# A change to a kernel

A Trainium2 kernel in Tile for eight cores. Each change is traced through the code before it is run; then its result is given, and at the end why.

## The inputs

From the reference program:

~~~python
D_MODEL = 1024
BATCH = 1
SEQ = 512
DEPTH = 2
GRID_W = 64
CTX_LEN = 256
N_MIXERS = 2
N_ATTN_LAYERS = (DEPTH + 1) // 2
N_SSM_LAYERS = DEPTH // 2
EPS = 1e-6
HEAD_DIM = 64
N_HEADS = D_MODEL // HEAD_DIM
N_KV_HEADS = N_HEADS // 4
Q_PER_KV = N_HEADS // N_KV_HEADS
Q_DIM = N_HEADS * HEAD_DIM
QKV_DIM = (N_HEADS + 2 * N_KV_HEADS) * HEAD_DIM
WINDOW = 128
BLOCK = 128
ROPE_FREQS = HEAD_DIM // 4
ROPE_BASE = 10000.0
D_INNER = 2 * D_MODEL
SSM_HEAD_DIM = 64
SSM_HEADS = D_INNER // SSM_HEAD_DIM
SSM_GROUPS = 8
HEADS_PER_GROUP = SSM_HEADS // SSM_GROUPS
D_STATE = 128
D_CONV = 3
CHUNK = 128
CONV_DIM = D_INNER + 2 * SSM_GROUPS * D_STATE
IN_PROJ_DIM = D_INNER + CONV_DIM + 2 * SSM_HEADS
D_FF = ((8 * D_MODEL // 3 + 255) // 256) * 256
kernel_name = "hybrid_swa_ssd_diffusion_trunk"
F32 = jnp.float32
~~~

The reference program's inputs, by name, type and shape, before any split over the cores:

~~~text
x: bfloat16 [1, 512, 1024]
c: bfloat16 [1, 1024]
ctx: bfloat16 [1, 256, 1024]
c_ctx: bfloat16 [1024]
ada_w: bfloat16 [2, 1024, 6144]
ada_b: bfloat16 [2, 6144]
norm_mix_g: bfloat16 [2, 1024]
norm_ffn_g: bfloat16 [2, 1024]
attn_w_qkv: bfloat16 [1, 1024, 1536]
attn_w_o: bfloat16 [1, 1024, 1024]
attn_sinks: bfloat16 [1, 16]
ssm_w_in: bfloat16 [1, 1024, 6208]
ssm_conv_w: bfloat16 [1, 3, 4096]
ssm_conv_b: bfloat16 [1, 4096]
ssm_dt_bias: bfloat16 [1, 2, 32]
ssm_A_log: bfloat16 [1, 2, 32]
ssm_D: bfloat16 [1, 32]
ssm_norm_g: bfloat16 [1, 2048]
ssm_w_out: bfloat16 [1, 2048, 1024]
ffn_w_gate: bfloat16 [2, 1024, 2816]
ffn_w_up: bfloat16 [2, 1024, 2816]
ffn_w_down: bfloat16 [2, 2816, 1024]
final_norm_g: bfloat16 [1024]
~~~

## The kernel

This version passes the check below. Parts that the changes do not touch are left out, as marked.

~~~python
import numpy as np
import ml_dtypes
from contextlib import ExitStack
from concourse import mybir
import concourse.bass as bass
BF = mybir.dt.bfloat16
F32 = mybir.dt.float32
I32 = mybir.dt.int32
AF = mybir.ActivationFunctionType
OP = mybir.AluOpType
AX = mybir.AxisListType
G8 = [list(range(8))]
ALL = ("core_a", "core_b", "hbm")
EPS = 1e-6
def input_shard_spec():
    return {
        "ada_w": (None, None, ALL),
        "ada_b": (None, ALL),
        "attn_w_o": (None, None, ALL),
        "ssm_w_out": (None, ALL, None),
        "ffn_w_gate": (None, None, ALL),
        "ffn_w_up": (None, None, ALL),
        "ffn_w_down": (None, ALL, None),
    }
def _consts():
    i = np.arange(128)
    a, b = i[:, None], i[None, :]
    parts = {}
    parts["ident"] = np.eye(128)
    parts["le"] = (a <= b) * 1.0
    parts["ge"] = (a >= b) * 1.0
    parts["gt"] = (a > b) * 1.0
    parts["lt"] = (a < b) * 1.0
    parts["nlo"] = np.where(b < a, -1e30, 0.0)
    parts["nhi"] = np.where(b > a, -1e30, 0.0)
    P = np.zeros((128, 128))
    for h in range(2):
        for ax in range(2):
            for f in range(16):
# ... lines 40 to 42 left out
                P[i1, i2] = 1.0
    parts["rot"] = P
    parts["ones"] = np.ones((128, 128))
    t = np.arange(512)
    row, col = t // 64, t % 64
# ... lines 48 to 50 left out
    for h in range(2):
        for ax in range(2):
            pos = (row if ax == 0 else col).astype(np.float32)
            ang = (pos[None, :] * inv[:, None]).astype(np.float32)
            for half in range(2):
                o = h * 64 + ax * 32 + half * 16
                cos[o:o + 16] = np.cos(ang)
                sin[o:o + 16] = np.sin(ang)
    parts["cos"] = cos
    parts["sin"] = sin
    parts["sel"] = (b[:, 0:112] - 48 == a % 16) * 1.0
    parts["m16"] = (a % 16 == b % 16) * 1.0
    off, o = {}, 0
    for k, v in parts.items():
        off[k] = (o, v.shape[1])
        o += v.shape[1]
    return np.concatenate(list(parts.values()), axis=1).astype(ml_dtypes.bfloat16), off
def kernel(tc, ins, outs):
    nc = tc.nc
    V, A, PE, PL, SP = nc.vector, nc.scalar, nc.tensor, nc.gpsimd, nc.sync
    arr, off = _consts()
    cdram = nc.inline_tensor(arr, name="kconsts")
    NC_ = arr.shape[1]
    pid = nc.partition_id()
    ds = bass.ds
    with tc.sbuf_pool(name="sb", bufs=1) as sb, tc.sbuf_pool(name="wk", bufs=2) as wk, \
            tc.psum_pool(name="ps", bufs=8) as ps:
        def pb(shape, dt=F32):
            return ps.tile(shape, dt, name="b", tag="b")
        def mm(out, l, r, start=True, stop=True, sk=False):
            return PE.matmul(out, lhsT=l, rhs=r, start=start, stop=stop, skip_group_check=sk)
        def newton_list(y, x, h, tmp, V=V):
            n = y.shape[-1]
            f = [lambda: V.tensor_scalar(y.bitcast(I32), x.bitcast(I32), 1, None, OP.logical_shift_right),
                 lambda: V.tensor_scalar(y.bitcast(I32), y.bitcast(I32), -1, 0x5F3759DF, OP.mult, OP.add)]
            for _ in range(2):
                for j in range(n):
                    f.append(lambda j=j: V.scalar_tensor_tensor(tmp[:, j:j + 1], y[:, j:j + 1], h[:, j:j + 1], y[:, j:j + 1], OP.mult, OP.mult))
                for j in range(n):
                    f.append(lambda j=j: V.scalar_tensor_tensor(y[:, j:j + 1], tmp[:, j:j + 1], 1.5, y[:, j:j + 1], OP.add, OP.mult))
            return f
        def rsqrt_list(y, x, h, tmp, ss, n, V=V):
            return [lambda: V.tensor_scalar(x, ss, 1.0 / n, EPS, OP.mult, OP.add),
                    lambda: V.tensor_scalar(h, ss, -0.5 / n, -0.5 * EPS, OP.mult, OP.add)] + newton_list(y, x, h, tmp, V)
        class after:
            def __init__(self, *insts):
                self.insts = insts
            def __enter__(self):
                self.es = ExitStack()
                for i in self.insts:
                    self.es.enter_context(tc.issue_after(i.ins))
            def __exit__(self, *a):
                return self.es.__exit__(*a)
        evac_i = [0]
        def evac(out, in_):
            evac_i[0] += 1
            if evac_i[0] % 2:
                A.copy(out, in_)
            else:
                V.tensor_copy(out, in_)
        onesf = sb.tile([128, 128], F32, name="onesf")
        V.memset(onesf[:], 1.0)
        ones1 = sb.tile([128, 2], F32, name="ones1")
        V.memset(ones1[:], 0.0)
        A.activation(ones1[:, 1:2], ones1[:, 0:1], AF.Silu)
        xt = wk.tile([96, 1024], BF, name="xt", tag="junk", bufs=3)
        SP.dma_start(out=xt[0:64, :], in_=ins["x"][0, ds(pid * 64, 64), :])
        SP.dma_start(out=xt[64:96, :], in_=ins["ctx"][0, ds(pid * 32, 32), :])
        c16 = sb.tile([16, 128], BF, name="c16")
        A.dma_start(out=c16[0:8, :], in_=ins["c"][0, :].rearrange("(k p) -> k p", p=128))
        A.dma_start(out=c16[8:16, :], in_=ins["c_ctx"][:].rearrange("(k p) -> k p", p=128))
        idt = sb.tile([128, 128], BF, name="idt")
        A.dma_start(out=idt[:], in_=cdram[:, 0:128])
        cst = sb.tile([128, NC_], BF, name="cst")
        def C(k, n=None):
            o, w = off[k]
            return cst[:, o:o + (n or w)]
        ident = idt[:]
        ada = [wk.tile([128, 8, 768], BF, name=f"ada{l}", tag="hh", bufs=3) for l in range(2)]
        for q in range(2):
            SP.dma_start(out=ada[0][:, 4 * q:4 * q + 4, :], in_=ins["ada_w"][0, 512 * q:512 * q + 512, :].rearrange("(k p) n -> p k n", p=128))
        rows = sb.tile([44, 128], BF, name="rows")
        rows2 = sb.tile([18, 128], BF, name="rows2")
        A.dma_start(out=rows[0:12, :], in_=ins["ada_b"][:, :].rearrange("l (k p) -> (l k) p", p=128))
        A.dma_start(out=rows[12:28, :], in_=ins["norm_mix_g"][:, :].rearrange("l (k p) -> (l k) p", p=128))
        A.dma_start(out=rows[28:44, :], in_=ins["norm_ffn_g"][:, :].rearrange("l (k p) -> (l k) p", p=128))
        cw, cb = ins["ssm_conv_w"], ins["ssm_conv_b"]
        small = sb.tile([128, 32], BF, name="small")
        gfb = sb.tile([64, 256], BF, name="gfb")
        wqkv = ins["attn_w_qkv"][0]
        kp = lambda ap: ap.rearrange("(k p) n -> p k n", p=128)
        kvh = pid // 2
        xo = sb.tile([128, 6, 128], BF, name="xo")
        wq = sb.tile([128, 8, 128], BF, name="wq")
        wv = sb.tile([128, 8, 64], BF, name="wv")
        wkd = sb.tile([128, 8, 128], BF, name="wkd")
        wo = sb.tile([128, 8, 128], BF, name="wo")
        junk = wk.tile([128, 1024], BF, name="junk", tag="junk", bufs=3)
        st = sb.tile([128, 8], F32, name="st")
        A.activation(junk[0:96, :], xt[:], AF.Square, accum_out=st[0:96, 0:1])
        for f in rsqrt_list(st[0:96, 2:3], st[0:96, 1:2], st[0:96, 3:4], st[0:96, 4:5], st[0:96, 0:1], 1024):
            f()
        xh = wk.tile([96, 1024], BF, name="xh", tag="junk", bufs=3)
        V.tensor_scalar(xh[:], xt[:], st[0:96, 2:3], None, OP.mult)
        xg_m = sb.tile([128, 8, 96], BF, name="xg_m")
# ... lines 156 to 159 left out
        xg = wk.tile([128, 8, 768], BF, name="xg", tag="hh", bufs=3)
        def gather(out, msg, stream, pat="R p f -> S p R f"):
            with tc.collective(replica_groups=G8, shared_outs=[out], sems=1, stream=stream) as cc:
                (r,) = cc.sems
                inc = cc.remote_dma_broadcast_einops(out, msg, remote_sem=r, repeat=pat)
                cc.wait_inc(r, inc, acquire=[out])
        def alltoall(out, msg, stream, pat="R p S f -> S p R f"):
            with tc.collective(replica_groups=G8, shared_outs=[out], sems=1, stream=stream) as cc:
                (r,) = cc.sems
                inc = cc.remote_dma_broadcast_einops(out, msg, remote_sem=r, rearrange=pat)
                cc.wait_inc(r, inc, acquire=[out])
        pT = pb([128, 16], BF)
        PE.transpose(pT[:], c16[:], ident[0:16, 0:16])
        scT = sb.tile([128, 16], BF, name="scT")
# ... lines 174 to 176 left out
        cols = sb.tile([128, 44], F32, name="cols")
# ... lines 178 to 180 left out
        def mod_mm(l):
            pm = pb([128, 6, 2])
            for j in range(6):
                for k in range(8):
                    mm(pm[:, j, :], ada[l][:, k, 128 * j:128 * j + 128],
                       scT[:].rearrange("p (s k) -> p k s", k=8)[:, k, :], k == 0, k == 7)
            mo = sb.tile([128, 12], F32, name=f"mo{l}")
            V.tensor_tensor(mo[:].rearrange("p (j s) -> p j s", s=2), pm[:],
                            cols[:, 6 * l:6 * l + 6].unsqueeze(2).to_broadcast([128, 6, 2]), OP.add)
            return mo
        def mod_ag(l, mo):
            mf = sb.tile([128, 8, 12], F32, name=f"mf{l}")
            if l == 0:
                with tc.collective(replica_groups=G8, shared_outs=[xg[:], mf[:]], sems=2, stream="a") as cc:
# ... lines 195 to 198 left out
                    cc.wait_inc(r1, i1, acquire=[mf[:]])
            else:
                gather(mf[:], mo[:], "m")
            mfs.append(mf)
            mods.append(mf[:].rearrange("p r (j s) -> p (r j) s", s=2))
        def mod_own(l):
            mf = mfs[l]
            ow = sb.tile([128, 6, 2], F32, name=f"own{l}")
            V.tensor_copy(ow[:], mf[:].rearrange("p r (j s) -> p (r j s)", s=2).rearrange("p (m d s) -> p m d s", m=6, s=2)[:, :, ds(pid, 1), :].rearrange("p m o s -> p (m o) s"))
            own.append(ow)
        mo0 = mod_mm(0)
        mod_ag(0, mo0)
        mod_own(0)
        def gate(t):
            V.tensor_copy(t, mo0[0:1, 0:1])
# ... lines 214 to 216 left out
        for u in range(2):
            SP.dma_start(out=wkd[:, :, 64 * u:64 * u + 64], in_=kp(wqkv[:, ds(kvh * 64 + 1024, 64)]))
        SP.dma_start(out=small[:, 0:2], in_=ins["attn_sinks"][0, ds(pid * 2, 2)].partition_broadcast(128))
        SP.dma_start(out=wq[:], in_=kp(wqkv[:, ds(pid * 128, 128)]))
        SP.dma_start(out=wv[:], in_=kp(wqkv[:, ds(kvh * 64 + 1280, 64)]))
        SP.dma_start(out=cst[:], in_=cdram[:, :])
        SP.dma_start(out=xo[:, 0:2, :], in_=ins["ctx"][0, :, ds(pid * 128, 128)].rearrange("(t p) d -> p t d", p=128))
        SP.dma_start(out=xo[:, 2:6, :], in_=ins["x"][0, :, ds(pid * 128, 128)].rearrange("(t p) d -> p t d", p=128))
        SP.dma_start(out=wo[:], in_=kp(ins["attn_w_o"][0]))
        for tap in range(3):
            r0 = 0
            if True:
                SP.dma_start(out=rows2[r0 + 4 * tap:r0 + 4 * tap + 2, :], in_=cw[0, tap, ds(pid * 256, 256)].rearrange("(k p) -> k p", p=128))
                SP.dma_start(out=rows2[r0 + 4 * tap + 2:r0 + 4 * tap + 4, :],
                             in_=cw[0, tap, 2048:4096].rearrange("(a c) -> a c", a=2)[:, ds(pid * 128, 128)])
        SP.dma_start(out=rows2[12:14, :], in_=cb[0, ds(pid * 256, 256)].rearrange("(k p) -> k p", p=128))
        SP.dma_start(out=rows2[14:16, :], in_=cb[0, 2048:4096].rearrange("(a c) -> a c", a=2)[:, ds(pid * 128, 128)])
        SP.dma_start(out=rows2[16:18, :], in_=ins["ssm_norm_g"][0, ds(pid * 256, 256)].rearrange("(k p) -> k p", p=128))
        for d in range(2):
            SP.dma_start(out=small[:, 4 + 4 * d:8 + 4 * d], in_=ins["ssm_dt_bias"][0, d, ds(pid * 4, 4)].partition_broadcast(128))
            SP.dma_start(out=small[:, 12 + 4 * d:16 + 4 * d], in_=ins["ssm_A_log"][0, d, ds(pid * 4, 4)].partition_broadcast(128))
        SP.dma_start(out=small[:, 20:24], in_=ins["ssm_D"][0, ds(pid * 4, 4)].partition_broadcast(128))
        for q in range(4):
            SP.dma_start(out=gfb[16 * q:16 * q + 16, :], in_=ins["final_norm_g"][256 * q:256 * q + 256].partition_broadcast(16))
        wg, wu, wd = [], [], []
        def alloc_ffn(l):
            wg.append(wk.tile([128, 8, 352], BF, name=f"wg{l}", tag="wg", bufs=1))
            wu.append(wk.tile([128, 8, 352], BF, name=f"wu{l}", tag="wu", bufs=1))
            wd.append(wk.tile([128, 3, 1024], BF, name=f"wd{l}", tag="wd", bufs=1))
        def load_ffn(l, src=None):
            alloc_ffn(l)
            if src is not None:
                V.tensor_copy(wg[l][0:1, 0, 0:1], src)
                V.tensor_copy(wu[l][0:1, 0, 0:1], src)
                V.tensor_copy(wd[l][0:1, 0, 0:1], src)
            SP.dma_start(out=wg[l][:], in_=kp(ins["ffn_w_gate"][l]))
            SP.dma_start(out=wu[l][:], in_=kp(ins["ffn_w_up"][l]))
            SP.dma_start(out=wd[l][:, 0:2, :], in_=ins["ffn_w_down"][l, 0:256, :].rearrange("(k p) n -> p k n", p=128))
            SP.dma_start(out=wd[l][0:96, 2, :], in_=ins["ffn_w_down"][l, 256:352, :])
        load_ffn(0)
        SP.dma_start(out=ada[1][:], in_=ins["ada_w"][1].rearrange("(k p) n -> p k n", p=128))
        win = ins["ssm_w_in"][0]
        wx = sb.tile([128, 8, 4, 128], BF, name="wx")
        wz = sb.tile([128, 8, 264], BF, name="wz")
        wdt = sb.tile([128, 8, 64], BF, name="wdt")
        wout = sb.tile([128, 2, 1024], BF, name="wout")
        sp_order.__exit__(None, None, None)
        def load_ssm(src):
# ... lines 265 to 274 left out
            SP.dma_start(out=wdt[:], in_=kp(win[:, 6144:6208]))
            SP.dma_start(out=wout[:], in_=ins["ssm_w_out"][0].rearrange("(k p) n -> p k n", p=128))
        gown = sb.tile([128, 4], F32, name="gown")
        V.tensor_copy(gown[:], cols[:, 12:44].rearrange("p (m d) -> p m d", d=8)[:, :, ds(pid, 1)].rearrange("p m o -> p (m o)"))
        Aown = sb.tile([128, 3, 2], F32, name="Aown")
        def aown(i, l, m, g):
            V.tensor_scalar(Aown[:, i, :], own[l][:, m, :], 1.0, gown[:, g:g + 1], OP.add, OP.mult)
        aown(0, 0, 4, 2)
        A0 = sb.tile([128, 8, 2], F32, name="A0")
        V.scalar_tensor_tensor(A0[:], mods[0][:, 8:16, :], 1.0, cols[:, 12:20].unsqueeze(2).to_broadcast([128, 8, 2]), OP.add, OP.mult)
        hT0 = wk.tile([128, 8, 768], BF, name="hT0", tag="hh", bufs=3)
        xgv = xg[:].rearrange("p r (k t) -> p r k t", k=8)
        res = sb.tile([128, 768], F32, name="res0")
        nsink = sb.tile([128, 2], F32, name="nsink")
        sinkf = sb.tile([128, 2], F32, name="sinkf")
        hs = [None]
        def hscale(k, c0, n, t0, tn, si):
            o = hT0[:, k, c0:c0 + n].rearrange("p (r t) -> p r t", r=8)
            i = xgv[:, :, k, t0:t0 + tn]
            if k % 8 in (2, 5, 7):
                A.activation(o, i, AF.Identity, bias=mods[0][:, k, si:si + 1], scale=A0[:, k, si:si + 1])
            else:
                hs[0] = V.tensor_scalar(o, i, A0[:, k, si:si + 1], mods[0][:, k, si:si + 1], OP.mult, OP.add)
        for k in range(8):
# ... lines 299 to 301 left out
        ET = mybir.EngineType
        man = tc.manual_schedule(engines={ET.PE, ET.DVE, ET.Activation})
        man.__enter__()
        qT = sb.tile([128, 768], BF, name="qT")
        kT = sb.tile([128, 768], BF, name="kT")
        vt = sb.tile([128, 6, 65], BF, name="vt")
        def vproj(t):
            p = pb([128, 64])
            for k in range(8):
                mm(p[:], hT0[:, k, 128 * t:128 * t + 128], wv[:, k, :], k == 0, k == 7)
            evac(vt[:, t, 0:64], p[:])
# ... lines 313 to 320 left out
        def proj_x(wt):
            p = pb([128, 512])
            for k in range(8):
                mm(p[:], wt[:, k, :], hT0[:, k, 256:768], k == 0, k == 7)
            raw = wk.tile([128, 512], BF, name="raw", tag="k1", bufs=4)
            A.copy(raw[:], p[:])
            return raw
        def rope(raw, dst):
            p2 = pb([128, 512])
            mm(p2[:], C("rot"), raw[:])
            t1 = wk.tile([128, 512], BF, name="ropet", tag="k1", bufs=4)
            V.tensor_tensor(t1[:], p2[:], C("sin"), OP.mult)
            V.tensor_tensor(raw[:], raw[:], C("cos"), OP.mult)
            V.tensor_tensor(dst[:, 256:768], raw[:], t1[:], OP.add)
        streams = [(0, 256), (256, 256), (512, 256)]
        oTs = [sb.tile([128, n], BF, name=f"oT{i}") for i, (_, n) in enumerate(streams)]
# ... lines 337 to 339 left out
        def attn_tiles(tq):
            kts = [(0, None), (1, None)]
            if tq >= 2:
                n = tq - 2
                for b in (n - 1, n, n + 1):
                    if 0 <= b < 4:
                        kts.append((2 + b, {n - 1: "nlo", n + 1: "nhi"}.get(b)))
            return kts
        flip = {"nlo": "nhi", "nhi": "nlo"}
        def score_all(tq, kts, dm=None):
            tr = dm is not None
            Ss = [pb([128, 4, 128]) for _ in range(2)]
            Sx = pb([128, 2, 128]) if len(kts) > 4 else None
            n4 = min(len(kts), 4)
            def score(o, kt, h, stop):
                ql, kl = qT[hps[h], 128 * tq:128 * tq + 128], kT[hps[h], 128 * kt:128 * kt + 128]
                return mm(o, kl if tr else ql, ql if tr else kl, not tr, stop, tr)
            def mask(o, m, stop):
                return mm(o, ident, C(flip[m] if tr else m), False, stop, tr)
            if tr:
                for h in range(2):
                    mm(Ss[h][:, 0:n4, :], C("ones"), dm[:, h:h + 1, :].to_broadcast([128, n4, 128]), True, False, True)
            for j, (kt, m) in enumerate(kts[:4]):
                last = j == n4 - 1 or not tr
                for h in range(2):
                    lp = score(Ss[h][:, j, :], kt, h, m is None and last)
                if m:
                    for h in range(2):
                        lp = mask(Ss[h][:, j, :], m, last)
            for kt, m in kts[4:]:
                ks, qs = kT[:, 128 * kt:128 * kt + 128], qz[:, :, 128 * (tq - 3):128 * (tq - 3) + 128]
                if tr:
                    mm(Sx[:], C("ones"), dm[:], True, False, True)
                    mm(Sx[:], ks, qs, False, False, True)
                    lp = mm(Sx[:], ident, C(flip[m]).unsqueeze(1).to_broadcast([128, 2, 128]), False, True, True)
                else:
                    for h in range(2):
                        mm(Sx[:, h, :], qs[:, h, :], ks, True, False)
                        lp = mm(Sx[:, h, :], ident, C(m), False, True)
            return Ss, Sx, lp
        def attn_A(tq):
# ... lines 381 to 383 left out
            mx = wk.tile([128, 12], F32, name="mx", tag="mx", bufs=4)
# ... lines 385 to 391 left out
            dm = wk.tile([128, 2, 128], BF, name="dm", tag="dm", bufs=2)
            for h in range(2):
                V.tensor_scalar(dm[:, h, :], ident, nm[:, h:h + 1], 8.0, OP.mult, OP.mult)
            nb = wk.tile([128, 2], BF, name="nb", tag="nb", bufs=2)
# ... lines 396 to 398 left out
        def attn_B(a):
            tq, kts, mx, dm, _, _ = a
            n4 = min(len(kts), 4)
            Ts, Tx, _ = score_all(tq, kts, dm)
            pr = wk.tile([128, 2, 5, 128], BF, name="pr", tag="pr", bufs=4)
            for h in range(2):
                A.activation(pr[:, h, 0:n4, :], Ts[h][:, 0:n4, :], AF.Exp, scale=0.125)
            if Tx is not None:
                A.activation(pr[:, :, 4, :], Tx[:], AF.Exp, scale=0.125)
            es = wk.tile([128, 2], F32, name="es", tag="es", bufs=4)
            A.activation(es[:], mx[:, 6:8], AF.Exp)
            return kts, pr, es
        def attn_P(b):
            kts, pr, es = b
            po = pb([128, 2, 65])
            for h in range(2):
                for j, (kt, _) in enumerate(kts):
                    mm(po[:, h, :], pr[:, h, j, :], vt[:, kt, :], j == 0, j == len(kts) - 1)
            rc = wk.tile([128, 2], F32, name="rc", tag="rc")
            V.tensor_tensor(rc[:], po[:, :, 64], es[:], OP.add)
            V.reciprocal(rc[:], rc[:])
            ob = wk.tile([128, 2, 64], BF, name="ob", tag="ob", bufs=3)
            V.tensor_tensor(ob[:], po[:, :, 0:64], rc[:].unsqueeze(2).to_broadcast([128, 2, 64]), OP.mult)
            return ob
        def attn_O(t, ob):
            si = t // 2
            pT = pb([128, 128], BF)
            PE.transpose(pT[:], ob[:].rearrange("p a b -> p (a b)"), ident)
            V.tensor_copy(oTs[si][:, 128 * (t % 2):128 * (t % 2) + 128], pT[:])
            if t % 2:
                r = wk.tile([128, 8, 256], BF, name="rcvo", tag="rcv", bufs=6)
                gather(r[:], oTs[si][:], si)
                rcv_o.append(r)
        uC = sb.tile([128, 3, 258], BF, name="uC")
        x3 = res[:, 256:768]
        DT = sb.tile([128, 6, 8], F32, name="DT")
        ab = sb.tile([128, 2, 6, 4], BF, name="ab")
        KT = [128, 128, 96]
        SRC = [1, 0, 0]
        x1 = x2 = res
        def axpy(dst, p, g, x):
            V.scalar_tensor_tensor(dst, p, g, x, OP.mult, OP.add)
        def send_a(x, n, ai, s):
            msgf = wk.tile([128, 130], F32, name="nmsg", tag="nmsg", bufs=3)
            sq = wk.tile([128, 256], BF, name="sq", tag="sq")
            A.activation(sq[:, 0:n], x, AF.Square)
            V.tensor_scalar(msgf[:].bitcast(BF)[:, 0:n], x, Aown[:, ai, s:s + 1], None, OP.mult)
            return msgf, sq
        def send_b(ms, n, stream):
            msgf, sq = ms
            nt = n // 128
            p = pb([128, 2])
            for j in range(nt):
                mm(p[:, j:j + 1], sq[:, 128 * j:128 * j + 128], C("ones", 1))
            V.tensor_copy(msgf[:, n // 2:n // 2 + nt], p[:, 0:nt])
            r = wk.tile([128, 8, 130], F32, name="rcvn", tag="rcv", bufs=6)
            gather(r[:, :, 0:n // 2 + nt], msgf[:, 0:n // 2 + nt], stream)
            return r
        class Ops:
            def __init__(self):
                self.todo = []
            def step(self, k=99):
                for f in self.todo[:k]:
                    f()
                del self.todo[:k]
        def recv_chain(r, n):
            nt = n // 128
            o = Ops()
            sm = wk.tile([128, 10], F32, name="nsm", tag="nsm", bufs=4)
            dg = wk.tile([128, 256], F32, name="dg", tag="dg", bufs=3)
            ssv = r[:, :, n // 2:n // 2 + nt].rearrange("p r t -> p t r")
            o.todo.append(lambda: V.tensor_reduce(sm[:, 0:nt], ssv, axis=AX.X, op=OP.add))
            o.todo += rsqrt_list(sm[:, 4:4 + nt], sm[:, 2:2 + nt], sm[:, 8:8 + nt], sm[:, 6:6 + nt], sm[:, 0:nt], 1024)
            for j in range(nt):
                o.todo.append(lambda j=j: V.tensor_scalar(dg[:, 128 * j:128 * j + 128], ident, sm[:, 4 + j:5 + j], None, OP.mult))
            o.sm, o.dg = sm, dg
            return o
        def recv_rb(ch, n):
            p = pb([128, n])
            ch.step()
            mm(p[:], onesf[:], ch.dg[:, 0:n])
            rb = wk.tile([128, 256], F32, name="rb", tag="rb", bufs=3)
            A.copy(rb[:, 0:n], p[:])
            return rb
        def ffn_bias(l, shv, ns):
            pbi = pb([128, 2, 3, ns])
            for gi, wt in enumerate((wg[l], wu[l])):
                for ct in range(3):
                    for k in range(8):
                        mm(pbi[0:KT[ct], gi, ct, :], wt[:, k, 128 * ct:128 * ct + KT[ct]], shv[:, k, 0:ns], k == 0, k == 7)
            fb = sb.tile([128, 2, 3, ns], F32, name=f"fb{l}")
            V.tensor_copy(fb[:, :, 0:2, :], pbi[:, :, 0:2, :])
            V.tensor_copy(fb[0:96, :, 2, :], pbi[0:96, :, 2, :])
            return fb
        def up_mm(l, r, ct, n, mid=None):
            p = pb([128, 2, 256])
            w = KT[ct]
            r16 = r[:].bitcast(BF)
            for gi, wt in enumerate((wg[l], wu[l])):
                for k in range(8):
                    mm(p[0:w, gi, 0:n], wt[:, k, 128 * ct:128 * ct + w], r16[:, k, 0:n], k == 0, k == 7)
                if gi == 0 and mid is not None:
                    mid()
            return p
        def up_ev(p, rb, ct, fb, s, n, act, nx):
            w = KT[ct]
            t = wk.tile([128, 2, 256], F32, name="gu", tag="gu", bufs=2)
            V.tensor_tensor(t[0:w, :, 0:n], p[0:w, :, 0:n], rb[0:w, 0:n].unsqueeze(1).to_broadcast([w, 2, n]), OP.mult)
            nx.step(4)
            sg = wk.tile([128, 256], BF, name="sg", tag="sg", bufs=3)
            A.activation(sg[0:w, 0:n], t[0:w, 0, 0:n], AF.Silu, bias=fb[0:w, 0, ct, s:s + 1])
            V.scalar_tensor_tensor(act[0:w, ct, 0:n], t[0:w, 1, 0:n], fb[0:w, 1, ct, s:s + 1], sg[0:w, 0:n], OP.add, OP.mult)
            nx.step(1)
        def ffn_up(l, r, fb, s, n, ch, mid=None):
            act = wk.tile([128, 3, 256], BF, name="act", tag="act", bufs=3)
            ps_ = [up_mm(l, r, 0, n), up_mm(l, r, 1, n)]
            rb = recv_rb(ch, n)
            ps_.append(up_mm(l, r, 2, n))
            nx = mid() if mid is not None else Ops()
            for ct in range(3):
                up_ev(ps_[ct], rb, ct, fb, s, n, act, nx)
            return (act, nx) if mid is not None else act
        def down0(act, n, stream):
            msg = wk.tile([128, 8, 256], BF, name="amsg", tag="amsg", bufs=2)
            for s2 in range(4):
                p = pb([128, 2, 256])
                for u in range(2):
                    for k in range(3):
                        mm(p[:, u, 0:n], wd[0][0:KT[k], k, 256 * s2 + 128 * u:256 * s2 + 128 * u + 128], act[0:KT[k], k, 0:n], k == 0, k == 2)
                evac(msg[:, 2 * s2:2 * s2 + 2, 0:n], p[:, :, 0:n])
            r = wk.tile([128, 8, 256], BF, name="rcva", tag="rcv", bufs=6)
            alltoall(r[:, :, 0:n], msg[:, :, 0:n], stream)
            return r
        def red0(r, si):
            s0, n = streams[si]
            p = pb([128, n])
            for R in range(8):
                mm(p[:], ident, r[:, R, 0:n], R == 0, R == 7)
            axpy(x2[:, s0:s0 + n], p[:], own[0][:, 5, SRC[si]:SRC[si] + 1], x1[:, s0:s0 + n])
            return send_a(x2[:, s0:s0 + n], n, 1, SRC[si])
        def wo_mm(si):
            s0, n = streams[si]
            p = pb([128, n])
            for R in range(8):
                mm(p[:], wo[:, R, :], rcv_o[si][:, R, :], R == 0, R == 7)
            axpy(x1[:, s0:s0 + n], p[:], own[0][:, 2, SRC[si]:SRC[si] + 1], res[:, s0:s0 + n])
            return send_a(x1[:, s0:s0 + n], n, 0, SRC[si])
        def residual(t0, t1):
            pT = pb([128, t1 - t0, 128], BF)
            for t in range(t0, t1):
                PE.transpose(pT[:, t - t0, :], xo[:, t, :], ident)
            A.copy(res[:, 128 * t0:128 * t1], pT[:].rearrange("p a b -> p (a b)"))
# ... lines 551 to 564 left out
        qz = sb.tile([128, 2, 256], BF, name="qz")
# ... lines 566 to 572 left out
        for t in range(2, 9):
# ... lines 574 to 589 left out
            if t == 3:
                Aneg = sb.tile([128, 8], F32, name="Aneg")
                A.activation(Aneg[:], small[:, 12:20], AF.Exp)
            if t == 5:
                sh0 = sb.tile([128, 8, 2], BF, name="sh0")
# ... lines 595 to 604 left out
        acts = [wk.tile([128, 3, 256], BF, name="act", tag="act", bufs=3) for _ in range(3)]
# ... lines 606 to 608 left out
        def mid1():
            rn1[1] = send_b(a1, 256, 1)
# ... lines 611 to 613 left out
        def mid2():
            rn1[2] = send_b(a2, 256, 2)
# ... lines 616 to 626 left out
        cols2 = sb.tile([128, 18], F32, name="cols2")
        V.tensor_copy(cols2[:], pT[:])
        wsum = sb.tile([128, 4], F32, name="wsum")
        V.tensor_tensor(wsum[:], cols2[:, 0:4], cols2[:, 4:8], OP.add)
        V.tensor_tensor(wsum[:], wsum[:], cols2[:, 8:12], OP.add)
        dtb = sb.tile([128, 8], F32, name="dtb")
        V.tensor_copy(dtb[:], small[:, 4:12])
        V.tensor_scalar(Aneg[:], Aneg[:], -1.0, None, OP.mult)
        Df = sb.tile([128, 4], F32, name="Df")
        V.tensor_copy(Df[:], small[:, 20:24])
        Did = sb.tile([128, 4, 128], BF, name="Did")
        for h in range(4):
            PL.tensor_scalar(Did[:, h, :], ident, Df[:, h:h + 1], None, OP.mult)
        dgw = sb.tile([128, 3, 4, 128], BF, name="dgw")
# ... lines 641 to 652 left out
        dgl = wk.tile([128, 8, 128], BF, name="dgl", tag="junk", bufs=3)
# ... lines 654 to 657 left out
        sh3 = sb.tile([128, 8, 1], BF, name="sh3")
        V.tensor_copy(sh3[:], mods[1][:, 24:32, 0:1])
        sh1 = sb.tile([128, 8, 2], BF, name="sh1")
# ... lines 661 to 667 left out
        def mid3():
            rn2[0] = send_b(a0, 256, 0)
# ... lines 670 to 675 left out
        scr1 = wk.tile([128, 8192], BF, name="scr1", tag="hh", bufs=3)
        scr2 = wk.tile([128, 8192], BF, name="scr2", tag="hh", bufs=3)
        BC = scr1[:, 0:1024].rearrange("p (i t) -> p i t", i=2)
# ... lines 679 to 686 left out
        xdt = sb.tile([128, 6, 8], F32, name="xdt")
        chs, rbs = [None] * 3, [None] * 3
        def dt_mm(si):
            r16 = rn2[si][:].bitcast(BF)
            pd = pb([128, 2, 8])
            for t in range(2):
                for k in range(8):
                    mm(pd[:, t, :], r16[:, k, 128 * t:128 * t + 128], wz[:, k, 256:264], k == 0, k == 7)
            return pd
        def dt_ev(si, pd):
            for t in range(2):
                V.scalar_tensor_tensor(xdt[:, 2 * si + t, :], pd[:, t, :], chs[si].sm[:, 4 + t:5 + t], dtbs[:, SRC[si], :], OP.mult, OP.add)
        def u_mm(si, ti):
            r16 = rn2[si][:].bitcast(BF)
            p = pb([128, 256])
            for k in range(8):
                mm(p[:], wx[:, k, ti, :], r16[:, k, 0:256], k == 0, k == 7)
            return p
        def u_ev(si, ti, p):
            dst = uC[:, ti, 1:257] if si == 0 else uT[:, ti, 256 * si - 255:256 * si + 1]
            V.tensor_tensor(dst, p[:], rbs[si][:], OP.mult)
        def conv_tm(u, o, t, s):
            p = pb([128, 384])
            mm(p[:], C("ones"), dcb[:, s].rearrange("p t i -> p (t i)"), True, False, True)
            for ti in range(3):
                for tap in range(3):
                    mm(p[:, 128 * ti:128 * ti + 128], u[:, ti, o + tap:o + tap + 128], dgw[:, tap, ti, :], False, ti == 2 and tap == 2, True)
            return p
        def conv_ev(t, p):
            A.activation(xtm[:, t, :], p[:], AF.Silu)
        def scale_x(eng, out, t, w):
            eng.tensor_tensor(out, xtm[:, t, 0:256].rearrange("p (h q) -> p h q", h=4).unsqueeze(1).to_broadcast([128, 2, 4, 64]),
                              w.unsqueeze(3).to_broadcast([128, 2, 4, 64]), OP.mult)
        def inv_col(si):
            iv = wk.tile([128, 2], BF, name="iv", tag="iv")
            V.tensor_tensor(iv[:], chs[si].sm[:, 2:4], chs[si].sm[:, 4:6], OP.mult)
            return iv
        def inv_row(iv):
            p = pb([1, 256])
            for j in range(2):
                mm(p[:, 128 * j:128 * j + 128], iv[:, j:j + 1], ident)
            ir = wk.tile([1, 256], BF, name="ir", tag="ir")
            A.copy(ir[:], p[:])
            return ir
        def z_mm(si, t, ir):
            p = pb([128, 256])
            for k in range(8):
                mm(p[:], rn2[si][:].bitcast(BF)[:, k, 128 * t:128 * t + 128], wz[:, k, 0:256], k == 0, False)
            mm(p[:], ir[:, 128 * t:128 * t + 128], bz[:], False, True)
            return p
        def z_ev(si, t, p):
            A.activation(szs[2 * si - 2 + t], p[:], AF.Silu, scale=chs[si].sm[:, 4 + t:5 + t])
# ... lines 739 to 742 left out
        bu = sb.tile([128, 4, 2], F32, name="bu")
# ... lines 744 to 752 left out
        bz = sb.tile([1, 256], BF, name="bz")
        A.copy(bz[:], pz[0:1, :])
        g2r = wk.tile([128, 1024], BF, name="g2r", tag="junk", bufs=3)
# ... lines 756 to 763 left out
        dtbs = sb.tile([128, 2, 8], F32, name="dtbs")
# ... lines 765 to 769 left out
        cbt = sb.tile([128, 2, 4], F32, name="cbt")
        V.tensor_tensor(cbt[:], bu[:].rearrange("p t s -> p s t"), wsum[:].unsqueeze(1).to_broadcast([128, 2, 4]), OP.mult)
        V.tensor_tensor(cbt[:], cbt[:], cols2[:, 12:16].unsqueeze(1).to_broadcast([128, 2, 4]), OP.add)
        dcb = sb.tile([128, 2, 3, 128], BF, name="dcb")
# ... lines 774 to 800 left out
        dum = sb.tile([128, 2], F32, name="dum")
# ... lines 802 to 818 left out
        RAs = [wk.tile([128, 2, 4, 128], BF, name="RA", tag="pr", bufs=4) for _ in range(4)]
        def ra_mk(c, d, eng):
            eng.tensor_tensor(RAs[c][:, d], m2[:, d, :].unsqueeze(1).to_broadcast([128, 4, 128]),
                              ab[:, d, 2 + c, :].unsqueeze(2).to_broadcast([128, 4, 128]), OP.mult)
# ... lines 823 to 829 left out
        u_ev(2, 2, pu[2])
        pu.append(u_mm(2, 3))
        ra_mk(2, 0, V)
        u_ev(2, 3, pu[3])
        ra_mk(3, 0, V)
        def decays(t0, nt, chained):
            p = pb([128, 6, nt, 4])
            fv, bv = ab[:, 0, t0:t0 + nt, :], ab[:, 1, t0:t0 + nt, :]
            if chained:
# ... lines 839 to 843 left out
                mm(p[:, 3, 0, :], C("lt"), ab[:, 1, t0, :])
            else:
                for i, (nm, v) in enumerate([("le", fv), ("ge", bv), ("gt", fv), ("lt", bv), ("ones", fv), ("ones", bv)]):
                    mm(p[:, i, :, :], C(nm), v)
            k0, k1 = (2, 4) if chained else (0, 6)
            E = sb.tile([128, 6, nt, 4], F32, name=f"E{nt}")
            A.activation(E[:, k0:k1], p[:, k0:k1], AF.Exp)
            w = sb.tile([128, nt, 2, 4], F32, name=f"wgt{nt}")
# ... lines 852 to 865 left out
        for t in range(2):
            xs = wk.tile([128, 2, 4, 64], BF, name="xs", tag="xs", bufs=3)
# ... lines 868 to 876 left out
        def bc_mm(i):
            p = pb([128, 512])
            for tap in range(3):
                mm(p[:], dgw[:, tap, 2 + i, :], uT[:, 2 + i, tap:tap + 512], tap == 0, tap == 2)
            A.activation(BC[:, i, :], p[:], AF.Silu, bias=cbt[:, 0, 2 + i:3 + i])
        def s_mm(c, eng):
            xs = wk.tile([128, 2, 4, 64], BF, name="xs", tag="xs", bufs=3)
            scale_x(eng, xs[:], 2 + c, w4[:, c])
            p = pb([128, 512])
            mm(p[:], xtm[:, 2 + c, 256:384], xs[:].rearrange("p d h q -> p (d h q)"))
            A.copy(Sst[:, c, :], p[:])
        def xd_mk(c):
            scale_x(PL, xd[:, c], 2 + c, DT[:, 2 + c, :].rearrange("p (d h) -> p d h", d=2))
        def step(eng, d, c):
            nx = c + 1 if d == 0 else c - 1
            tot = E[:, 4 + d, c, :].unsqueeze(2).to_broadcast([128, 4, 64])
            eng.tensor_tensor(hbf[:, d, nx], hbf[:, d, c], tot, OP.mult)
            eng.tensor_tensor(hbf[:, d, nx], hbf[:, d, nx], Sst[:, c, 256 * d:256 * d + 256].rearrange("p (h q) -> p h q", h=4), OP.add)
        s_mm(0, PL)
        s_mm(3, V)
        step(PL, 0, 0)
        bc_mm(0)
        s_mm(2, V)
        step(V, 1, 3)
        bc_mm(1)
        s_mm(1, V)
        step(V, 1, 2)
        step(V, 1, 1)
        xd_mk(0)
        step(PL, 0, 1)
        xd_mk(1)
        step(PL, 0, 2)
        xd_mk(2)
        xd_mk(3)
# ... lines 911 to 913 left out
        dsel = sb.tile([128, 8, 128], BF, name="dsel")
        PL.memset(dsel[:], 0.0)
        PL.tensor_copy(dsel[:, ds(pid, 1), :], ident.unsqueeze(1))
        yss = [sb.tile([128, 10], F32, name=f"yss{i}") for i in range(2)]
        Ms, t1s, ygs, ry = {}, {}, {}, []
        pos = {}
        CB = wk.tile([128, 4, 2, 128], BF, name="CB", tag="CB", bufs=1)
        def cb_mk():
            pc = pb([128, 4, 128])
            for c in range(4):
                mm(pc[:, c, :], BC[:, 0, 128 * c:128 * c + 128], BC[:, 1, 128 * c:128 * c + 128])
            V.tensor_tensor(CB[:, 0], m2, pc[:, 0:1, :].to_broadcast([128, 2, 128]), OP.mult)
            V.tensor_tensor(CB[:, 1], m2, pc[:, 1:2, :].to_broadcast([128, 2, 128]), OP.mult)
            cb = wk.tile([128, 2, 128], BF, name="cb", tag="dm", bufs=2)
            A.copy(cb[:], pc[:, 2:4, :])
            for c in range(2, 4):
                PL.tensor_tensor(CB[:, c], m2, cb[:, c - 2:c - 1, :].to_broadcast([128, 2, 128]), OP.mult)
        def po_mm(c):
            pos[c] = pb([128, 512])
            for d in range(2):
                mm(pos[c][:, 256 * d:256 * d + 256], BC[:, 1, 128 * c:128 * c + 128], hbf[:, d, c].rearrange("p h q -> p (h q)"))
        def m_mk(c):
            M = wk.tile([128, 2, 4, 128], BF, name="M", tag="pr", bufs=4)
            V.tensor_tensor(M[:], Gms[c].unsqueeze(1).to_broadcast([128, 2, 4, 128]),
                            CB[:, c].unsqueeze(2).to_broadcast([128, 2, 4, 128]), OP.mult)
            Ms[c] = M
        def t_mk(c):
            t1 = wk.tile([128, 2, 4, 64], BF, name="t1", tag="k1", bufs=4)
            V.tensor_tensor(t1[:], pos[c][:].rearrange("p (d h q) -> p d h q", d=2, h=4),
                            E[:, 0:2, c, :].unsqueeze(3).to_broadcast([128, 2, 4, 64]), OP.mult)
            t1s[c] = t1
        def py(c):
            t = 2 + c
            p = pb([128, 256])
            for h in range(4):
                mm(p[:, 64 * h:64 * h + 64], Did[:, h, :], xtm[:, t, 64 * h:64 * h + 64], h == 0, False, True)
            for h in range(4):
                for d in range(2):
                    mm(p[:, 64 * h:64 * h + 64], Ms[c][:, d, h, :], xd[:, c, d, h, :], False, False, True)
            for d in range(2):
                mm(p[:], ident, t1s[c][:, d].rearrange("p h q -> p (h q)"), False, d == 1, True)
            yg = wk.tile([128, 256], BF, name="yg", tag="yg")
            V.tensor_tensor(yg[:], p[:], szs[c], OP.mult)
            jk = wk.tile([128, 256], BF, name="jk", tag="jk")
            A.activation(jk[:], yg[:], AF.Square, accum_out=yss[c // 2][:, c % 2:c % 2 + 1])
            ygs[c] = yg
        def tr(c):
            pT = pb([128, 2, 128], BF)
            for u in range(2):
                PE.transpose(pT[:, u, :], ygs[c][:, 128 * u:128 * u + 128], ident)
            for u in range(2):
                A.activation(yT[:, u, 128 * c:128 * c + 128], pT[:, u, :], AF.Copy, scale=cols2[:, 16 + u:17 + u])
        def yr(hf, eng):
            y = yss[hf]
            o = Ops()
            o.todo += rsqrt_list(y[:, 4:6], y[:, 2:4], y[:, 8:10], y[:, 6:8], y[:, 0:2], 256, eng)
            return o
        def wout_mm(hf, mid=None):
            y = yss[hf]
            msg = wk.tile([128, 8, 256], BF, name="amsg", tag="amsg", bufs=2)
            for tt in range(2):
                for q in range(2):
                    p = pb([128, 512])
                    for u in range(2):
                        mm(p[:], yT[:, u, 256 * hf + 128 * tt:256 * hf + 128 * tt + 128], wout[:, u, 512 * q:512 * q + 512], u == 0, u == 1)
                    o = msg[:, 4 * q:4 * q + 4, 128 * tt:128 * tt + 128]
                    pv = p[:].rearrange("p (s d) -> p s d", s=4)
                    if q:
                        A.activation(o, pv, AF.Copy, scale=y[:, 4 + tt:5 + tt])
                    else:
                        V.tensor_scalar(o, pv, y[:, 4 + tt:5 + tt], None, OP.mult)
                    if q + tt == 0 and mid is not None:
                        mid()
            r = wk.tile([128, 8, 256], BF, name="rcva", tag="rcv", bufs=6)
            alltoall(r[:], msg[:], 1 + hf)
            ry.append(r)
        cb_mk()
        po_mm(0)
# ... lines 992 to 1003 left out
        tr(0)
        pz2.append(z_mm(2, 1, ir))
        tr(1)
        yr(0, V).step()
        py(2)
        z_ev(2, 1, pz2[1])
        po_mm(3)
        def red1(hf):
            p = pb([128, 256])
            for tt in range(2):
                for R in range(8):
                    mm(p[:, 128 * tt:128 * tt + 128], ry[hf][:, R, 128 * tt:128 * tt + 128], ident, R == 0, R == 7)
            axpy(x3[:, 256 * hf:256 * hf + 256], p[:], own[1][:, 2, 0:1], x2[:, 256 + 256 * hf:512 + 256 * hf])
            return send_a(x3[:, 256 * hf:256 * hf + 256], 256, 2, 0)
        rn3 = [None, None]
        wout_mm(0)
        m_mk(3)
        t_mk(3)
        tr(2)
        py(3)
        fb1 = ffn_bias(1, sh3, 1)
        m16 = sb.tile([64, 64], F32, name="m16")
        V.tensor_copy(m16[:], C("m16")[0:64, 0:64])
        tr(3)
        yr(1, V).step()
        x3b = sb.tile([128, 512], BF, name="x3b")
        a0 = red1(0)
        def mid0():
            rn3[0] = send_b(a0, 256, 1)
        wout_mm(1, mid0)
        A.copy(x3b[:, 0:256], x3[:, 0:256])
        rf = [wk.tile([128, 2, 1024], BF, name=f"rf{i}", tag="rcv", bufs=6) for i in range(2)]
        fm = [None, None]
        def down1(hf, act, tt):
            if tt == 0:
                fm[hf] = wk.tile([128, 2, 1024], BF, name="fmsg", tag="amsg", bufs=2)
            msg = fm[hf]
            for q in range(2):
                p = pb([128, 512])
                o = p[:]
                mm(o, x3b[:, 256 * hf + 128 * tt:256 * hf + 128 * tt + 128], dsel[:, 4 * q:4 * q + 4, :].rearrange("p a b -> p (a b)"), True, False)
                for k in range(3):
                    mm(o, act[0:KT[k], k, 128 * tt:128 * tt + 128], wd1g[0:KT[k], k, 512 * q:512 * q + 512], False, k == 2)
                evac(msg[:, tt, 512 * q:512 * q + 512], o)
            alltoall(rf[hf][:, tt, :], msg[:, tt, :], 2 * hf + tt, "R (S p) f -> S (R p) f")
        ov = outs[0][0].rearrange("(h t r p) (q d) -> h t q p r d", h=2, t=2, r=8, q=4)
        def final(hf, tt):
            o = C("sel")
            pf = pb([64, 256])
            fs = sb.tile([64, 6], F32, name=f"fs{hf}{tt}")
            jk = wk.tile([128, 256], BF, name="jk", tag="jk")
            pg = wk.tile([128, 256], F32, name="pfg", tag="rb", bufs=3)
            for q in range(4):
                mm(pf[:], o[:, 48 - 16 * q:112 - 16 * q], rf[hf][:, tt, 256 * q:256 * q + 256], q == 0, q == 3)
            A.activation(jk[0:64, :], pf[:], AF.Square, accum_out=fs[:, 0:1])
            V.tensor_tensor(pg[0:64, :], pf[:], gfb[:], OP.mult)
            pss = pb([64, 1])
            mm(pss[:], m16[:], fs[:, 0:1])
            for f in rsqrt_list(fs[:, 2:3], fs[:, 1:2], fs[:, 3:4], fs[:, 4:5], pss[:], 1024):
                f()
            ob = wk.tile([128, 256], BF, name="ob_f", tag="yg")
            V.tensor_scalar(ob[0:64, :], pg[0:64, :], fs[:, 2:3], None, OP.mult)
            og = wk.tile([64, 8, 256], BF, name="og", tag="hh", bufs=3)
            gather(og[:], ob[0:64, :], 2 * hf + tt)
            for q in range(4):
                (A if hf * tt and q >= 2 else SP).dma_start(out=ov[hf, tt, q], in_=og[16 * q:16 * q + 16, :, :])
        ch0 = recv_chain(rn3[0], 256)
        ch0.step()
        act0, act1 = [wk.tile([128, 3, 256], BF, name="act", tag="act", bufs=3) for _ in range(2)]
        p0 = up_mm(1, rn3[0], 0, 256)
        rb0 = recv_rb(ch0, 256)
        a1 = red1(1)
        def mid1():
            rn3[1] = send_b(a1, 256, 2)
        p1 = up_mm(1, rn3[0], 1, 256, mid1)
# ... lines 1079 to 1083 left out
        up_ev(p2, rb0, 2, fb1, 0, 256, act0, ch1)
        ch1.step()
        p0 = up_mm(1, rn3[1], 0, 256)
        p1 = up_mm(1, rn3[1], 1, 256)
        rb1 = recv_rb(ch1, 256)
        up_ev(p0, rb1, 0, fb1, 0, 256, act1, nothing)
        p2 = up_mm(1, rn3[1], 2, 256)
        up_ev(p1, rb1, 1, fb1, 0, 256, act1, nothing)
        down1(0, act0, 0)
        up_ev(p2, rb1, 2, fb1, 0, 256, act1, nothing)
        down1(0, act0, 1)
        down1(1, act1, 0)
        final(0, 0)
        down1(1, act1, 1)
        final(0, 1)
        final(1, 0)
        final(1, 1)
        man.__exit__(None, None, None)
~~~

## The check

Each version is built for the chip and then run in the instruction-level simulator with its race detector on. The run must end, and the outputs must be finite and agree with the reference within bounds. A version can fail by a data race, a semaphore race, a deadlock, NaN or inf, wrong values, a read of memory that it has not written, or a refusal by the build. The simulator fills memory that was never written with NaN and refuses most reads of bytes that still belong to an earlier tile. Tile gives a tile its slot at its first write; tiles of one tag take their slots in the order in which the code first writes them, while other ready work may be reordered; a deadlock over slots is found when the kernel is built.

## Change 1, to the kernel above

~~~diff
--- before.py
+++ after.py
@@ -1045,9 +1045,9 @@
                 for k in range(3):
                     mm(o, act[0:KT[k], k, 128 * tt:128 * tt + 128], wd1g[0:KT[k], k, 512 * q:512 * q + 512], False, k == 2)
                 evac(msg[:, tt, 512 * q:512 * q + 512], o)
-            alltoall(rf[hf][:, tt, :], msg[:, tt, :], 2 * hf + tt, "R (S p) f -> S (R p) f")
-        ov = outs[0][0].rearrange("(h t r p) (q d) -> h t q p r d", h=2, t=2, r=8, q=4)
-        def final(hf, tt):
+            alltoall(rf[hf][:, tt, :], msg[:, tt, :], 2 * hf + tt, "R (p S) f -> S (R p) f")
+        ov = outs[0][0].rearrange("(h t p r) (q d) -> h t q p r d", h=2, t=2, r=8, q=4)
+        def final_mm(hf, tt):
             o = C("sel")
             pf = pb([64, 256])
             fs = sb.tile([64, 6], F32, name=f"fs{hf}{tt}")
@@ -1056,17 +1056,22 @@
             for q in range(4):
                 mm(pf[:], o[:, 48 - 16 * q:112 - 16 * q], rf[hf][:, tt, 256 * q:256 * q + 256], q == 0, q == 3)
             A.activation(jk[0:64, :], pf[:], AF.Square, accum_out=fs[:, 0:1])
-            V.tensor_tensor(pg[0:64, :], pf[:], gfb[:], OP.mult)
             pss = pb([64, 1])
             mm(pss[:], m16[:], fs[:, 0:1])
-            for f in rsqrt_list(fs[:, 2:3], fs[:, 1:2], fs[:, 3:4], fs[:, 4:5], pss[:], 1024):
-                f()
+            ch = Ops()
+            ch.todo.append(lambda: V.tensor_tensor(pg[0:64, :], pf[:], gfb[:], OP.mult))
+            ch.todo += rsqrt_list(fs[:, 2:3], fs[:, 1:2], fs[:, 3:4], fs[:, 4:5], pss[:], 1024)
+            return hf, tt, ch, fs, pg
+        def final_out(st_):
+            hf, tt, ch, fs, pg = st_
+            ch.step()
             ob = wk.tile([128, 256], BF, name="ob_f", tag="yg")
             V.tensor_scalar(ob[0:64, :], pg[0:64, :], fs[:, 2:3], None, OP.mult)
             og = wk.tile([64, 8, 256], BF, name="og", tag="hh", bufs=3)
             gather(og[:], ob[0:64, :], 2 * hf + tt)
-            for q in range(4):
-                (A if hf * tt and q >= 2 else SP).dma_start(out=ov[hf, tt, q], in_=og[16 * q:16 * q + 16, :, :])
+            SP.dma_start(out=ov[hf, tt], in_=og[:].rearrange("(q p) r d -> q p r d", q=4))
+        def final(hf, tt):
+            final_out(final_mm(hf, tt))
         ch0 = recv_chain(rn3[0], 256)
         ch0.step()
         act0, act1 = [wk.tile([128, 3, 256], BF, name="act", tag="act", bufs=3) for _ in range(2)]
@@ -1096,6 +1101,14 @@
         final(0, 0)
         down1(1, act1, 1)
         final(0, 1)
-        final(1, 0)
-        final(1, 1)
+        f0 = final_mm(1, 0)
+        f0[2].step(4)
+        f1 = final_mm(1, 1)
+        f0[2].step(1)
+        f1[2].step(1)
+        while f0[2].todo:
+            f0[2].step(1)
+            f1[2].step(2)
+        final_out(f0)
+        final_out(f1)
         man.__exit__(None, None, None)
~~~

### Trace

1. The diff, in order.
 - `down1`: the alltoall pattern goes from `"R (S p) f"` to `"R (p S) f"`. It touches `msg` (tag `amsg`) and `rf` (tag `rcv`), on stream `2 * hf + tt`.
 - `ov`: the token split goes from `(h t r p)` to `(h t p r)`.
 - `final` is split into `final_mm` and `final_out`. The `pg` product and the rsqrt list become deferred thunks in an `Ops`. Touched are two PSUM tiles of tag `b`, `fs`, `jk`, `pg` (tag `rb`), `ob_f` (tag `yg`) and `og` (tag `hh`).
 - The output: four DMAs per tile on SP or A become one on SP, with `og` viewed as `q p r d`.
 - The tail: `final(1,0)` and `final(1,1)` are interleaved by steps.

2. Do the token permutations agree? Take core S and tile (hf, tt).
 - Under the new pattern, S receives in partition `16*R + p` the source partition `8*p + S` of core R. For S=0 those sources are 0, 8, ..., 120; for S=3 they are 3, 11, ..., 123; for S=7 they are 7, ..., 127. All 128 are used once.
 - `sel` is `b - 48 == a % 16`. Slice q starts at `48 - 16*q`, so it maps input partition a to output row `16*q + a%16`. Accumulating q=0..3 gives `pf[16*q + p]` as the sum over R of token `8*p + S`, features `256*q..256*q+255`.
 - The old code summed the same way over another token set, so no constant depends on the order.

3. Does anything else in the tail know the old order? `gfb[16*q:16*q+16]` holds gains by q only. `m16` adds rows with equal `a % 16`, so it joins the four q parts of one p. `x3b` and `dsel` add the residual before the exchange, in sender order. All are independent of which token p stands for.

4. Does the output undo the permutation? `gather` places core r's row `16*q + p` at `og[16*q + p, r, :]`, which is token `8*p + r`. The new `ov` gives token `256*h + 128*t + 8*p + r`, column `256*q + d`. Example: h=1, t=0, p=2, r=5 is token 256+16+5=277; core 5 received source partition 21 of that tile, which is 277. It agrees.

5. The source of the exchange now has a partition step of 8, with 16 partitions of 1024 elements per destination. It is a DMA operand, not a compute operand, and the step lies in the partition dimension p. The Trainium skill's DMA rules warn about later dims that step partitions; here S selects the receiver. How the helper lowers it is not printed. Its receiving side, `S (R p) f`, is unchanged.

6. The single output DMA. `og` is `[64, 8, 256]`, with rows of 2048 bf16 = 4096 bytes. The view has q stepping 16 rows (4), p stepping one row (16), r stepping 256 (8), d stepping 1 (256). The destination has q step 256, p step 8192, r step 1024, d step 1. Since 8 * 1024 = 8192, p and r join into one run of 128 tokens, so the DRAM side needs only three dims.
 Does the second dim of the source, stepping a whole partition, mis-address? The Trainium skill's DMA page (Bandwidth & Descriptors) warns that an SBUF-side pattern whose non-leading dim steps whole partitions builds and runs, but lands inside one partition's row on the chip. Its example is a transposed one.

7. Refining step 6: here q and p keep their order. 4 x 16 rows with steps 16 and 1 name partitions 0..63 in ascending order, each with its full 4096 bytes. This is the same walk as `og[:]`, so it can be stated as one leading partition dim of 64. If it is issued with q leading, p would advance 4096 bytes within partitions 0, 16, 32 and 48, past the 4096-byte row. Which form is issued is builder behaviour that is not printed. By the named elements the copy is right; the warning stays as a real risk.

8. Count the deferred list. `pg` is 1, x and h are 2, and Newton with n=1 is 2 + 2*(1+1) = 6, so the total is 9.
 - `f0.step(4)`: pg, x, h and the shift; 5 remain.
 - After `final_mm(1,1)`, each takes one: f0 has 4 left, f1 has 8.
 - The while loop makes 4 trips: f0 goes 4, 3, 2, 1, 0 and f1 goes 8, 6, 4, 2, 0.
 `final_out` then steps empty lists. `fs[:, 2:3]` is complete before it scales `pg` in both cases.

9. Do the closures capture the right tiles? `pg`, `pf` and `pss` are locals of each `final_mm` call, and `rsqrt_list` takes slices of that call's `fs`, named `fs10` and `fs11`. `final` for hf=0 runs the same two functions in sequence. `pss` is read by vector ops, a single PSUM input each with immediates, which is legal.

10. Does the interleave cross over slots?
 - PSUM: the two finals hold `pf` and `pss` twice, four of eight banks. `pf` is read by `Square` on ScalarE and later by the deferred product on VectorE; Tile orders same-bank access within a tensor.
 - Tag `jk` (bufs=2): written and done within each `Square`.
 - Tag `rb` (bufs=3): first writes go pg(1,0) then pg(1,1), in code order. Two are live and earlier ones have had their last read in `final(0, 1)`.
 - Tag `yg` (bufs=2): ob(1,0) then ob(1,1).
 Nothing in f0 waits on a later instruction.

11. Queues. In manual order VectorE takes four f0 ops, then f0 and f1 alternately. f1's first op needs `rf[1][:, 1, :]`, sent by `down1(1, act1, 1)` before `final(0, 1)`, so it arrives without any help from f0's gather. Gathers follow on streams 2 and 3 in the same order on every core. The fourth `og` reuses a slot of `hh` (bufs=3); its earlier user's last access is an SP DMA, which depends on nothing later. No cycle appears.

12. Weighing. The permutation, counts, slots and order all close. The riskiest access is `in_=og[:].rearrange("(q p) r d -> q p r d", q=4)`. It closes only in that q and p in order name the 64 contiguous partitions that `gather(og[:], ...)` filled, and that `ov` names the matching tokens. If the split partition dim is kept in the issued form, wrong output data or a refused access would come first. The forecast is a pass, with that one doubt kept large.

Verdict before the run: it passes the check (chance of passing: 56 in 100).

### Result

The version read memory that it had not written, or went out of bounds.

~~~text
concourse.bass_interp.WorkerFailure: Worker process crashed during simulation: 1 (exit code 1), 2 (exit code 1), 3 (exit code 1), 4 (exit code 1), 5 (exit code 1), 7 (exit code 1), 8 (exit code 1)
Worker 1 raised ValueError: og_2642: access pattern [[32768, 4], [256, 128], [1, 256]] at element offset 0, with 2-byte elements, spans bytes [0, 65536) of each partition, counted from the tensor's first byte there, but the tensor's bytes there are [0, 4096). On trn2 a run past the end does not wrap into the next partition: it lands on whatever is allocated after the tensor in the same one. Keep the access inside the tensor, or allocate one tensor that covers the whole range
(The other workers' errors are in this exception's `raised`, and on stderr.)
~~~

## Trying a fix

Step 7 names it: the pattern was issued with q leading. [32768, 4] is q over 16 rows of 2048; p and r merged into [256, 128], hence 65536 bytes against 4096. Give each q its own DMA, with p leading; no other printed SBUF view splits partitions this way.

~~~diff
--- before.py
+++ after.py
@@ -1070,5 +1070,6 @@
             og = wk.tile([64, 8, 256], BF, name="og", tag="hh", bufs=3)
             gather(og[:], ob[0:64, :], 2 * hf + tt)
-            SP.dma_start(out=ov[hf, tt], in_=og[:].rearrange("(q p) r d -> q p r d", q=4))
+            for q in range(4):
+                SP.dma_start(out=ov[hf, tt, q], in_=og[16 * q:16 * q + 16, :, :])
         def final(hf, tt):
             final_out(final_mm(hf, tt))
~~~

Each source slice now leads with 16 partitions and stays inside its 4096 bytes, as in the kernel before the change, while `ov[hf, tt, q]` has the matching shape 16, 8, 256. The new token order, deferred lists and interleaved tail remain. The DRAM side can now join p and r, which must not disturb the leading partition dim. The stepped `(p S)` exchange could still hide wrong values, and the later tiles may not have run yet. Both risks look small. Chance of passing: 86 in 100.

The patched version passed the check.

The run confirms that four partition-leading DMAs per tile cure the fault, and that the new token order and interleaved tail give right values; it was not run on a chip. Given up is the single output DMA. With rows ordered `4*p + q`, by another `sel`, `m16` and `gfb`, and also the old token order, p would step 1024 and q 256 in the output, so on both sides they could join into one leading dim of 64. With the new token order p steps 8192 in the output, and reordering the rows alone would not join them.

## Why change 1 failed

The deciding rule is in the message and the Trainium skill's DMA page, which measured it on trn2: partitions come from dim 0 alone, and later steps run on along the same partition. A chip would store unrelated SBUF bytes. Before the change, each q had its own DMA from `og[16 * q:16 * q + 16, :, :]`, so its 16 partitions led the pattern.

The trace in hindsight. Step 6 asked the right question and cited the deciding rule, then weakened it with "Its example is a transposed one". The rule covers any SBUF-side pattern whose non-leading dim steps whole partitions (a destination walked through a DGE shape register is exempt), and p steps one.

Step 7 went wrong at "This is the same walk as `og[:]`, so it can be stated as one leading partition dim of 64." That assumed q and p would be joined again, while the printed `rearrange` puts q first. The order of the named elements does not decide which partitions are reached. Step 7 even worked out the overrun past 4096 bytes, and step 12 still forecast a pass.

The counts in step 8 and the token arithmetic in steps 2 and 4 recount correctly, and the patched version passed with that token order kept.

To carry over. When a change merges several SBUF DMAs by splitting the partition dim in a `rearrange`, write the [step, count] list and check that only dim 0 steps partitions and that the later dims stay within one row's bytes.
